# A change to a kernel

A Trainium2 kernel in Tile for eight cores. Each change is traced through the code before it is run; then its result is given, and at the end why.

## The inputs

From the reference program:

~~~python
D_MODEL = 1024
BATCH = 1
SEQ = 2048
DEPTH = 1
CHUNK = 64
RET_HEADS = 4
RET_HEAD_DIM = D_MODEL // 8
RET_WIDTH = RET_HEADS * RET_HEAD_DIM
POOL_WINDOWS = (2, 4, 8, 16)
POOL_GROUPS = len(POOL_WINDOWS)
POOL_GROUP_DIM = D_MODEL // 8
POOL_WIDTH = POOL_GROUPS * POOL_GROUP_DIM
MIX_WIDTH = RET_WIDTH + POOL_WIDTH
IN_WIDTH = 4 * RET_WIDTH + POOL_WIDTH
D_FF = ((8 * D_MODEL // 3 + 127) // 128) * 128
CONV_WIDTH = 3
ROPE_BASE = 10000.0
LN_EPS = 1e-5
RMS_EPS = 1e-6
DEEPNORM_ALPHA = (2.0 * DEPTH) ** 0.25
DEEPNORM_BETA = (8.0 * DEPTH) ** -0.25
kernel_name = "hybrid_retention_pool_convffn_deepnorm"
_drawn_inputs = setup_float32
def setup_float32(seed: int = 0) -> dict:
    key = jax.random.key(0)
    ks = jax.random.split(key, 20)
    f32 = jnp.float32
    L = DEPTH
    x = jax.random.normal(ks[0], (BATCH, SEQ, D_MODEL), f32)
    sd = D_MODEL ** -0.5
    w_qk = jax.random.normal(ks[1], (L, D_MODEL, 2 * RET_WIDTH), f32) * sd
    w_v = jax.random.normal(ks[2], (L, D_MODEL, RET_WIDTH), f32) * sd * DEEPNORM_BETA
    w_g = jax.random.normal(ks[3], (L, D_MODEL, RET_WIDTH), f32) * sd
    w_p = jax.random.normal(ks[4], (L, D_MODEL, POOL_WIDTH), f32) * sd * DEEPNORM_BETA
    w_in = jnp.concatenate([w_qk, w_v, w_g, w_p], axis=-1)
    w_pool = jax.random.normal(ks[5], (L, POOL_GROUPS, POOL_GROUP_DIM, POOL_GROUP_DIM), f32) * POOL_GROUP_DIM ** -0.5
    pool_scale = 1.0 + 0.1 * jax.random.normal(ks[6], (L, POOL_WIDTH), f32)
    w_out = jax.random.normal(ks[7], (L, MIX_WIDTH, D_MODEL), f32) * MIX_WIDTH ** -0.5 * DEEPNORM_BETA
    ln1_g = 1.0 + 0.05 * jax.random.normal(ks[8], (L, D_MODEL), f32)
    ln1_b = 0.02 * jax.random.normal(ks[9], (L, D_MODEL), f32)
    w_up = jax.random.normal(ks[10], (L, D_MODEL, 2 * D_FF), f32) * sd * DEEPNORM_BETA
    conv_w = jax.random.normal(ks[11], (L, CONV_WIDTH, D_FF), f32) * CONV_WIDTH ** -0.5
    conv_b = 0.02 * jax.random.normal(ks[12], (L, D_FF), f32)
    w_down = jax.random.normal(ks[13], (L, D_FF, D_MODEL), f32) * D_FF ** -0.5 * DEEPNORM_BETA
    ln2_g = 1.0 + 0.05 * jax.random.normal(ks[14], (L, D_MODEL), f32)
    ln2_b = 0.02 * jax.random.normal(ks[15], (L, D_MODEL), f32)
    return {"x": x, "w_in": w_in, "w_pool": w_pool, "pool_scale": pool_scale, "w_out": w_out,
            "ln1_g": ln1_g, "ln1_b": ln1_b, "w_up": w_up, "conv_w": conv_w, "conv_b": conv_b,
            "w_down": w_down, "ln2_g": ln2_g, "ln2_b": ln2_b}
def setup_float32(seed=0):
    import zlib
    import numpy as np
    out = dict(_drawn_inputs(seed))
    spreads = {}
    factors = {'pool_scale': 3.073, 'ln1_b': 2.852, 'conv_b': 8.0, 'ln2_b': 2.869}
    for name, (base, spread) in spreads.items():
        noise = np.random.default_rng([zlib.crc32(name.encode()), seed]).standard_normal(out[name].shape)
        drawn = base * np.exp(spread * noise) if base else spread * noise
        out[name] = __import__('jax').numpy.asarray(drawn.astype(out[name].dtype))
    for name, factor in factors.items():
        out[name] = (out[name] * factor).astype(out[name].dtype)
    return out
def setup_inputs():
    return {k: jnp.asarray(v).astype(jnp.bfloat16) for k, v in setup_float32(0).items()}
~~~

## The kernel

This version passes the check below. Lines that stand in the diff are not repeated here, as marked.

~~~python
import numpy as np
# ... lines 2 to 7 stand in the diff
ALU = mybir.AluOpType
AX = mybir.AxisListType
NR = 8
TOK = 256
HALO = 16
NFF = 22
ALPHA = 2.0 ** 0.25
# ... lines 15 to 21 stand in the diff
    h = np.arange(4, dtype=np.float64)
    lg = np.log(1.0 - 2.0 ** (-5.0 - h))
    inv = 10000.0 ** (-np.arange(0, 128, 2, dtype=np.float64) / 128)
    inv = inv.astype(np.float32).astype(np.float64)
    core = np.zeros((NR, 128, C_N), np.float64)
    p = np.arange(128)
    for r in range(NR):
        for t in range(2):
            pos = r * TOK + t * 128 + p
            ang = (pos[:, None].astype(np.float32) * inv[None, :].astype(np.float32)).astype(np.float64)
            c, s = np.cos(ang), np.sin(ang)
            core[r, :, C_COS + t * 128 : C_COS + t * 128 + 64] = c
            core[r, :, C_COS + t * 128 + 64 : C_COS + t * 128 + 128] = c
# ... lines 35 to 43 stand in the diff
            pos = r * TOK + np.arange(HALO) + 1
            core[r, :, C_COR + g * 16 : C_COR + g * 16 + 16] = w / np.minimum(pos, w)
# ... lines 46 to 71 stand in the diff
        tc.sbuf_pool(name="act", bufs=1) as pp,
        tc.sbuf_pool(name="tmp", bufs=2) as tp,
        tc.psum_pool(name="mm", bufs=6) as mp,
        tc.psum_pool(name="tr", bufs=2) as trp,
    ):
        pool_a = tc.sbuf_pool(name="pa", bufs=1)
        ap = pool_a.__enter__()
        def mm_tile():
            return mp.tile([128, 512], F32, tag="mm", name="mm")
        def tr_tile():
# ... lines 82 to 142 stand in the diff
        nc.vector.memset(onesm[:], 1.0 / 128)
        epsr = cp.tile([128, 1], F32, name="epsr")
# ... lines 145 to 150 stand in the diff
            for k in range(8):
                nc.tensor.transpose(pt[:, k, :], xs[t][:, k * 128 : (k + 1) * 128], ident[:])
            c0 = HALO + t * 128
            nc.vector.tensor_copy(xT[:, 0:4, c0 : c0 + 128], pt[:, 0:4, :])
            nc.scalar.copy(xT[:, 4:8, c0 : c0 + 128], pt[:, 4:8, :])
        kps = [mm_tile() for _ in range(2)]
        vps = [mm_tile() for _ in range(2)]
        for k in range(8):
            for t in range(2):
                lhs = xT[:, k, HALO + t * 128 : HALO + t * 128 + 128]
                nc.tensor.matmul(kps[t][:], lhs, kvw[k // 4][:, k % 4, 0:512], start=k == 0, stop=k == 7)
                nc.tensor.matmul(vps[t][:], lhs, kvw[k // 4][:, k % 4, 512:1024], start=k == 0, stop=k == 7)
        def rope(ps, t, name):
            r = ap.tile([128, 4, 128], BF, name=name)
            a = tp.tile([128, 4, 128], BF, tag="ropea", name="ropea")
            b = tp.tile([128, 4, 2, 64], BF, tag="ropeb", name="ropeb")
            pv = ps[:].rearrange("p (h d) -> p h d", h=4)
            cosb = ct[:, C_COS + t * 128 : C_COS + t * 128 + 128].unsqueeze(1).to_broadcast([128, 4, 128])
            nc.vector.tensor_mul(a[:], pv, cosb)
            pv4 = ps[:].rearrange("p (h u d) -> p h u d", h=4, u=2)
            for u in range(2):
                sb = ct[:, C_SIN + t * 128 + u * 64 : C_SIN + t * 128 + u * 64 + 64]
                nc.vector.tensor_mul(b[:, :, u, :], pv4[:, :, 1 - u, :], sb.unsqueeze(1).to_broadcast([128, 4, 64]))
            nc.vector.tensor_add(r[:], a[:], b[:].rearrange("p h u d -> p h (u d)"))
            return r
        vt, kr, kd = [], [], []
        for t in range(2):
            v = ap.tile([128, 4, 128], BF, name=f"v{t}")
            nc.scalar.copy(v[:], vps[t][:].rearrange("p (h d) -> p h d", h=4))
            vt.append(v)
            kr.append(rope(kps[t], t, f"kr{t}"))
            d = ap.tile([128, 4, 128], BF, name=f"kd{t}")
# ... lines 183 to 188 stand in the diff
                nc.tensor.matmul(ups[:, h * 128 : h * 128 + 128], kd[t][:, h, :], vt[t][:, h, :], start=t == 0, stop=t == 1)
        u = ap.tile([128, 512], BF, name="u")
        nc.scalar.copy(u[:], ups[:])
        ua = ap.tile([128, 8, 512], BF, name="ua")
# ... lines 193 to 203 stand in the diff
            for e in range(2):
                for k in range(8):
# ... lines 206 to 255 stand in the diff
                h = hp * 2 + hh
                o = hh * 256
                nc.tensor.matmul(rp[:, o : o + 256], vt[0][:, h, :], sT[h][:, 0:256], start=True, stop=False)
                nc.tensor.matmul(rp[:, o + 128 : o + 256], vt[1][:, h, :], sT[h][:, 256:384], start=False, stop=False)
# ... lines 260 to 274 stand in the diff
        nc.gpsimd.tensor_add(sws[0][:, :, 1:272], pf[:, :, 1:272], pf[:, :, 0:271])
        for g in range(1, 4):
            sh, lo = 2 ** g, 2 ** (g + 1) - 1
            nc.gpsimd.tensor_add(sws[g][:, :, lo:272], sws[g - 1][:, 1:, lo:272], sws[g - 1][:, 1:, lo - sh : 272 - sh])
        pl = ap.tile([128, 4, 256], BF, name="pl")
        for g in range(4):
            sw = sws[g][:, 0, :]
            nc.gpsimd.tensor_mul(sw[:, 16:32], sw[:, 16:32], ct[:, C_COR + g * 16 : C_COR + g * 16 + 16])
            nc.vector.scalar_tensor_tensor(pl[:, g, :], sw[:, 16:272], 0.5 ** (g + 1), pf[:, g, 16:272], op0=ALU.mult, op1=ALU.subtract)
        for g2 in range(2):
            ps = mm_tile()
            for gg in range(2):
# ... lines 287 to 335 stand in the diff
                with tc.collective(replica_groups=G8, shared_outs=[hr[:]], sems=1) as cc:
                    inc = cc.remote_dma_broadcast_einops(
# ... lines 338 to 400 stand in the diff
~~~

## The check

Each version is built for the chip and then run in the instruction-level simulator with its race detector on. The run must end, and the outputs must be finite and agree with the reference within bounds. A version can fail by a data race, a semaphore race, a deadlock, NaN or inf, wrong values, a read of memory that it has not written, or a refusal by the build. The simulator fills memory that was never written with NaN and refuses most reads of bytes that still belong to an earlier tile. Tile gives a tile its slot at its first write; tiles of one tag take their slots in the order in which the code first writes them, while other ready work may be reordered; a deadlock over slots is found when the kernel is built.

## Change 1, to the kernel above

~~~diff
--- before.py
+++ after.py
@@ -2,6 +2,12 @@
 import ml_dtypes
 from concourse import mybir
 import concourse.bass as bass
+from concourse.libnrt import (
+    TRN2_NUM_CORES_PER_NODE as NODE,
+    PhysicalAddress,
+    get_dma_mask_from_physical,
+    logical_to_physical_core_id,
+)
 BF = mybir.dt.bfloat16
 F32 = mybir.dt.float32
 ACT = mybir.ActivationFunctionType
@@ -15,7 +21,8 @@
 LN_EPS = 1e-5
 RMS_EPS = 1e-6
 G8 = [list(range(8))]
-C_COS, C_SIN, C_WT, C_ONE, C_COR, C_HM, C_KD, C_N = 0, 256, 512, 544, 552, 616, 617, 625
+C_COS, C_SIN, C_WT, C_ONE, C_COR, C_HM, C_KD, C_N = 0, 256, 512, 520, 528, 592, 593, 601
+MID = 3
 def input_shard_spec():
     return {}
 def _tables():
@@ -35,9 +42,8 @@
             core[r, :, C_SIN + t * 128 : C_SIN + t * 128 + 64] = -s
             core[r, :, C_SIN + t * 128 + 64 : C_SIN + t * 128 + 128] = s
             for hh in range(4):
-                core[r, :, C_KD + t * 4 + hh] = np.exp(lg[hh] * (TOK - 1 - (t * 128 + p))) * 128 ** -0.5
-        for q in range(r):
-            core[r, :, C_WT + q * 4 : C_WT + q * 4 + 4] = np.exp(lg * TOK * (r - 1 - q))
+                core[r, :, C_KD + t * 4 + hh] = np.exp(lg[hh] * (TOK - 1 - (t * 128 + p) + TOK * (MID - r))) * 128 ** -0.5
+        core[r, :, C_WT : C_WT + r] = 1.0
         if r > 0:
             core[r, :, C_ONE + r - 1] = 1.0
         for g, w in enumerate((2, 4, 8, 16)):
@@ -46,26 +52,30 @@
         core[r, :, C_HM] = 1.0 if r > 0 else 0.0
     j = np.arange(128)[:, None]
     i = np.arange(256)[None, :]
-    blk = np.zeros((128, 4 * 384 + 1024), np.float64)
+    blk = np.zeros((128, 4 * 384), np.float64)
+    qd = np.zeros((NR, 128, 4, 256), np.float64)
     for hh in range(4):
         m = np.where((j // 64) <= (i // 64), np.exp(lg[hh] * np.abs(i - j)), 0.0) * 128 ** -0.5
         blk[:, hh * 384 : hh * 384 + 256] = m
         blk[:, hh * 384 + 256 : hh * 384 + 384] = m[:, :128]
-        blk[:, 1536 + hh * 256 : 1536 + hh * 256 + 256] = np.exp(lg[hh] * (np.arange(256) + 1.0))[None, :]
+        for r in range(NR):
+            qd[r, :, hh, :] = np.exp(lg[hh] * (np.arange(256) + 1.0 + TOK * (r - 1 - MID)))[None, :]
     return (
         core.reshape(NR * 128, C_N).astype(np.float32),
         blk.astype(ml_dtypes.bfloat16),
+        qd.reshape(NR * 128, 1024).astype(ml_dtypes.bfloat16),
         np.eye(128).astype(ml_dtypes.bfloat16),
     )
 def kernel(tc, ins, outs):
     nc = tc.nc
-    core_np, blk_np, id_np = _tables()
+    core_np, blk_np, qd_np, id_np = _tables()
     core_d = nc.inline_tensor(core_np, name="coretab")
     blk_d = nc.inline_tensor(blk_np, name="blktab")
+    qd_d = nc.inline_tensor(qd_np, name="qdtab")
     id_d = nc.inline_tensor(id_np, name="idtab")
     x, w_in, w_out, w_up, w_down = ins["x"][0], ins["w_in"][0], ins["w_out"][0], ins["w_up"][0], ins["w_down"][0]
     out = outs[0][0]
-    pid = nc.sync.partition_id()
+    pid = nc.partition_id([mybir.EngineType.SP, mybir.EngineType.Pool])
     with (
         tc.sbuf_pool(name="const", bufs=1) as cp,
         tc.sbuf_pool(name="wts", bufs=10) as wp,
@@ -82,61 +92,63 @@
             return trp.tile([128, 8, 128], BF, tag="tr", name="tr")
         def wtile(name):
             return wp.tile([128, 4096], BF, tag="w", name="w")
+        warm = cp.tile([128, 512], BF, name="warm")
+        nc.vector.memset(warm[:], 0.0)
         ident = cp.tile([128, 128], BF, name="ident")
         nc.scalar.dma_start(out=ident[:], in_=id_d[:, :])
         xs = [pp.tile([128, 1024], BF, name=f"xs{t}") for t in range(2)]
         xh = ap.tile([16, 1024], BF, name="xh")
-        for t in range(2):
-            nc.sync.dma_start(out=xs[t][:], in_=x[bass.ds(pid * TOK + t * 128, 128), :])
         w_inv = w_in.rearrange("(k p) f -> p k f", p=128)
-        kvw = []
-        for c in range(2):
-            w = wtile("kv")
-            wv = w[:].rearrange("p (k f) -> p k f", k=4)
-            for s in range(2):
-                k0 = c * 4 + s * 2
-                nc.sync.dma_start(out=wv[:, s * 2 : s * 2 + 2, :], in_=w_inv[:, k0 : k0 + 2, 512:1536])
-            kvw.append(wv)
-        ct = cp.tile([128, C_N], F32, name="ct")
-        nc.sync.dma_start(out=ct[:], in_=core_d[bass.ds(pid * 128, 128), :])
+        kvw = [wtile("kv")[:].rearrange("p (k f) -> p k f", k=4) for _ in range(2)]
+        def load_kv(k0):
+            nc.sync.dma_start(out=kvw[k0 // 4][:, k0 % 4 : k0 % 4 + 2, :], in_=w_inv[:, k0 : k0 + 2, 512:1536])
         def colchunk(src, c0, n, k=8):
             w = wtile("c")
             wv = w[:, : k * n].rearrange("p (k f) -> p k f", k=k)
-            nc.sync.dma_start(out=wv, in_=src[:, :, c0 : c0 + n])
-            return wv
-        qw = colchunk(w_inv, 0, 512)
+            return wv, nc.sync.dma_start(out=wv, in_=src[:, :, c0 : c0 + n])
+        for t in range(2):
+            nc.sync.dma_start(out=xs[t][:], in_=x[bass.ds(pid * TOK + t * 128, 128), :])
+        for k0 in (0, 2, 4, 6):
+            load_kv(k0)
+        ct = cp.tile([128, C_N], F32, name="ct")
+        nc.sync.dma_start(out=ct[:], in_=core_d[bass.ds(pid * 128, 128), :])
         nc.sync.dma_start(out=xh[:], in_=x[bass.ds((pid * TOK + (2048 - HALO)) % 2048, HALO), :])
-        blk = cp.tile([128, 2560], BF, name="blk")
-        nc.scalar.dma_start(out=blk[:], in_=blk_d[:, :])
-        gw = colchunk(w_inv, 1536, 512)
-        pw = colchunk(w_inv, 2048, 512)
+        qw, _ = colchunk(w_inv, 0, 512)
+        pw, _ = colchunk(w_inv, 2048, 512)
         prow = cp.tile([108, 128], BF, name="prow")
         nc.scalar.dma_start(out=prow[0:66, :], in_=ins["conv_w"][0].rearrange("j (k p) -> (j k) p", p=128))
         nc.scalar.dma_start(out=prow[66:88, :], in_=ins["conv_b"][0].rearrange("(k p) -> k p", p=128))
         nc.scalar.dma_start(out=prow[88:96, :], in_=ins["ln1_g"][0].rearrange("(k p) -> k p", p=128))
         nc.scalar.dma_start(out=prow[96:104, :], in_=ins["ln1_b"][0].rearrange("(k p) -> k p", p=128))
         nc.scalar.dma_start(out=prow[104:108, :], in_=ins["pool_scale"][0].rearrange("(k p) -> k p", p=128))
+        gw, _ = colchunk(w_inv, 1536, 512)
+        blk = cp.tile([128, 1536], BF, name="blk")
+        nc.sync.dma_start(out=blk[:], in_=blk_d[:, :])
+        qdt = cp.tile([128, 4, 256], BF, name="qdt")
+        nc.sync.dma_start(out=qdt[:].rearrange("p a b -> p (a b)"), in_=qd_d[bass.ds(pid * 128, 128), :])
         plw = cp.tile([128, 4, 128], BF, name="plw")
-        nc.scalar.dma_start(out=plw[:], in_=ins["w_pool"][0].rearrange("g c d -> c g d"))
+        nc.sync.dma_start(out=plw[:], in_=ins["w_pool"][0].rearrange("g c d -> c g d"))
         w_outv = w_out.rearrange("(k p) f -> p k f", p=128)
-        wo = []
-        for c in range(2):
-            w = wtile("o")
-            wv = w[:].rearrange("p (k f) -> p k f", k=4)
-            nc.sync.dma_start(out=wv, in_=w_outv[:, c * 4 : c * 4 + 4, :])
-            wo.append(wv)
+        wo, held = [], None
+        for c in (1, 0):
+            wv = wtile("o")[:].rearrange("p (k f) -> p k f", k=4)
+            d = nc.sync.dma_start(out=wv, in_=w_outv[:, c * 4 : c * 4 + 4, :])
+            held = held or d
+            wo.insert(0, wv)
         w_upv = w_up.rearrange("(k p) f -> p k f", p=128)
-        wu = [colchunk(w_upv, c * 512, 512) for c in range(11)]
+        wu = []
         vecs = {}
-        for nm in ("ln1_g", "ln1_b", "ln2_g", "ln2_b"):
-            vecs[nm] = cp.tile([128, 1024], BF, name=nm)
-            nc.sync.dma_start(out=vecs[nm][:], in_=ins[nm][0].partition_broadcast(128))
+        for c in range(11):
+            wu.append(colchunk(w_upv, c * 512, 512)[0])
+            if c == 2:
+                for nm in ("ln1_g", "ln1_b", "ln2_g", "ln2_b"):
+                    vecs[nm] = cp.tile([128, 1024], BF, name=nm)
+                    nc.sync.dma_start(out=vecs[nm][:], in_=ins[nm][0].partition_broadcast(128))
         w_dnv = w_down.rearrange("(k p) f -> p k f", p=128)
         wd = []
         for c in range(6):
             n = 4 if c < 5 else 2
-            w = wtile("d")
-            wv = w[:, : n * 1024].rearrange("p (k f) -> p k f", k=n)
+            wv = wtile("d")[:, : n * 1024].rearrange("p (k f) -> p k f", k=n)
             nc.sync.dma_start(out=wv, in_=w_dnv[:, c * 4 : c * 4 + n, :])
             wd.append(wv)
         onesm = cp.tile([128, 128], BF, name="onesm")
@@ -145,6 +157,11 @@
         nc.vector.memset(epsr[:], RMS_EPS)
         nhalf = cp.tile([128, 1], F32, name="nhalf")
         nc.vector.memset(nhalf[:], -0.5)
+        sched = tc.manual_schedule(engines={mybir.EngineType.PE})
+        sched.__enter__()
+        wps = mm_tile()
+        for _ in range(9):
+            nc.tensor.matmul(wps[:], warm[:, 0:128], warm[:], start=True, stop=True)
         xT = ap.tile([128, 8, HALO + TOK], BF, name="xT")
         for t in range(2):
             pt = tr_tile()
@@ -183,6 +200,10 @@
             kdb = ct[:, C_KD + t * 4 : C_KD + t * 4 + 4].unsqueeze(2).to_broadcast([128, 4, 128])
             nc.vector.tensor_mul(d[:], kr[t][:], kdb)
             kd.append(d)
+        qps = [mm_tile() for _ in range(2)]
+        for t in range(2):
+            for k in range(8):
+                nc.tensor.matmul(qps[t][:], xT[:, k, HALO + t * 128 : HALO + t * 128 + 128], qw[:, k, :], start=k == 0, stop=k == 7)
         ups = mm_tile()
         for h in range(4):
             for t in range(2):
@@ -193,11 +214,30 @@
         with tc.collective(replica_groups=G8, shared_outs=[ua[:]], sems=1) as cc:
             inc = cc.remote_dma_broadcast_einops(ua[:], u[:], remote_sem=cc.sems[0], repeat="R p f -> S p R f")
             cc.wait_inc(cc.sems[0], inc, acquire=[ua[:]])
-        qps = [mm_tile() for _ in range(2)]
-        for t in range(2):
-            for k in range(8):
-                nc.tensor.matmul(qps[t][:], xT[:, k, HALO + t * 128 : HALO + t * 128 + 128], qw[:, k, :], start=k == 0, stop=k == 7)
+        tc.add_manual_dep(
+            held.ins, cc.last_trigger.ins.name,
+            mybir.DependencyInfo(mybir.DependencyClass.Sync, mybir.DependencyReason.DATA), reason="state exchange first",
+        )
         qr = [rope(qps[t], t, f"qr{t}") for t in range(2)]
+        kT = ap.tile([128, 4, 256], BF, name="kT")
+        qT = ap.tile([128, 4, 256], BF, name="qT")
+        def transpose_heads(src, dst, t):
+            pt = tr_tile()
+            for h in range(4):
+                nc.tensor.transpose(pt[:, h, :], src[:, h, :], ident[:])
+            nc.vector.tensor_copy(dst[:, :, t * 128 : t * 128 + 128], pt[:, 0:4, :])
+        pth = tr_tile()
+        for k in range(8):
+            nc.tensor.transpose(pth[:, k, 0:16], xh[:, k * 128 : (k + 1) * 128], ident[0:16, 0:16])
+        nc.vector.tensor_copy(xT[:, :, 0:HALO], pth[:, :, 0:16])
+        for t in range(2):
+            transpose_heads(kr[t], kT, t)
+        pf = ap.tile([128, 4, 272], F32, name="pf")
+        for g in range(4):
+            ps = mm_tile()
+            for k in range(8):
+                nc.tensor.matmul(ps[:, 0:272], pw[:, k, g * 128 : g * 128 + 128], xT[:, k, :], start=k == 0, stop=k == 7)
+            nc.scalar.copy(pf[:, g, :], ps[:, 0:272])
         sg = ap.tile([128, 4, 256], BF, name="sg")
         for e2 in range(2):
             ps = mm_tile()
@@ -206,50 +246,32 @@
                     c0 = (e2 * 2 + e) * 128
                     nc.tensor.matmul(ps[:, e * 256 : e * 256 + 256], gw[:, k, c0 : c0 + 128], xT[:, k, HALO:], start=k == 0, stop=k == 7)
             nc.scalar.activation(sg[:, e2 * 2 : e2 * 2 + 2, :], ps[:].rearrange("p (a b) -> p a b", a=2), ACT.Silu)
-        kT = ap.tile([128, 4, 256], BF, name="kT")
-        qT = ap.tile([128, 4, 256], BF, name="qT")
-        for t in range(2):
-            for (src, dst) in ((kr[t], kT), (qr[t], qT)):
-                pt = tr_tile()
-                for h in range(4):
-                    nc.tensor.transpose(pt[:, h, :], src[:, h, :], ident[:])
-                nc.vector.tensor_copy(dst[:, :, t * 128 : t * 128 + 128], pt[:, 0:4, :])
+        nc.scalar.preload_act_table_set("natural_log_exp_and_others")
+        for t in range(2):
+            transpose_heads(qr[t], qT, t)
         qd = ap.tile([128, 4, 256], BF, name="qd")
-        nc.vector.tensor_mul(qd[:], qT[:], blk[:, 1536:2560].rearrange("p (h i) -> p h i", h=4))
+        nc.vector.tensor_mul(qd[:], qT[:], qdt[:])
         sT = []
         for h in range(4):
             ps = mm_tile()
             nc.tensor.matmul(ps[:, 0:256], kT[:, h, 0:128], qT[:, h, :], start=True, stop=True)
             nc.tensor.matmul(ps[:, 256:384], kT[:, h, 128:256], qT[:, h, 128:256], start=True, stop=True)
-            s = ap.tile([128, 384], BF, name=f"sT{h}")
-            nc.vector.tensor_mul(s[:], ps[:, 0:384], blk[:, h * 384 : h * 384 + 384])
-            sT.append(s)
-        sacc = ap.tile([128, 4, 128], F32, name="sacc")
+            st = ap.tile([128, 384], BF, name=f"sT{h}")
+            nc.vector.tensor_mul(st[:], ps[:, 0:384], blk[:, h * 384 : h * 384 + 384])
+            sT.append(st)
+        for r in range(7):
+            nc.vector.tensor_scalar(ua[:, r, :], ua[:, r, :], ct[:, C_WT + r : C_WT + r + 1], None, op0=ALU.mult)
+        nc.vector.tensor_add(ua[:, 0:3, :], ua[:, 0:3, :], ua[:, 3:6, :])
+        nc.vector.tensor_add(ua[:, 0, :], ua[:, 0, :], ua[:, 1, :])
+        nc.vector.tensor_add(ua[:, 2, :], ua[:, 2, :], ua[:, 6, :])
         sb = ap.tile([128, 4, 128], BF, name="sb")
-        for h in range(4):
-            for r in range(7):
-                ur = ua[:, r, h * 128 : h * 128 + 128]
-                wsc = ct[:, C_WT + r * 4 + h : C_WT + r * 4 + h + 1]
-                if r == 0:
-                    nc.vector.tensor_scalar(sacc[:, h, :], ur, wsc, None, op0=ALU.mult)
-                else:
-                    dst = sb if r == 6 else sacc
-                    nc.vector.scalar_tensor_tensor(dst[:, h, :], ur, wsc, sacc[:, h, :], op0=ALU.mult, op1=ALU.add)
-        pth = tr_tile()
-        for k in range(8):
-            nc.tensor.transpose(pth[:, k, 0:16], xh[:, k * 128 : (k + 1) * 128], ident[0:16, 0:16])
-        nc.vector.tensor_copy(xT[:, :, 0:HALO], pth[:, :, 0:16])
+        nc.vector.tensor_add(sb[:].rearrange("p a b -> p (a b)"), ua[:, 0, :], ua[:, 2, :])
         prt = tr_tile()
         nc.tensor.transpose(prt[:, 0, 0:108], prow[:], ident[0:108, 0:108])
         prm = cp.tile([128, 108], F32, name="prm")
         nc.vector.tensor_copy(prm[:], prt[:, 0, 0:108])
-        pf = ap.tile([128, 4, 272], F32, name="pf")
-        for g in range(4):
-            ps = mm_tile()
-            for k in range(8):
-                nc.tensor.matmul(ps[:, 0:272], pw[:, k, g * 128 : g * 128 + 128], xT[:, k, :], start=k == 0, stop=k == 7)
-            nc.scalar.copy(pf[:, g, :], ps[:, 0:272])
         mixT = ap.tile([128, 8, 256], BF, name="mixT")
+        rps, sqs = [], []
         for hp in range(2):
             rp = mm_tile()
             for hh in range(2):
@@ -260,15 +282,18 @@
                 nc.tensor.matmul(rp[:, o : o + 256], sb[:, h, :], qd[:, h, :], start=False, stop=True)
             sq = tp.tile([128, 512], BF, tag="sq", name="sq")
             nc.scalar.activation(sq[:], rp[:], ACT.Square)
-            ms = mm_tile()
-            nc.tensor.matmul(ms[:], onesm[:], sq[:], start=True, stop=True)
-            lv = tp.tile([128, 512], F32, tag="lv", name="lv")
+            rps.append(rp)
+            sqs.append(sq)
+        def rms(hp):
+            ms = trp.tile([128, 512], F32, tag="tr", name="ms")
+            nc.tensor.matmul(ms[:], onesm[:], sqs[hp][:], start=True, stop=True)
+            lv = tp.tile([128, 512], F32, tag="zg", name="lv")
             nc.scalar.activation(lv[:], ms[:], ACT.Ln, bias=epsr[:])
             rs = tp.tile([128, 512], BF, tag="rs", name="rs")
             nc.scalar.activation(rs[:], lv[:], ACT.Exp, scale=-0.5)
             rg = tp.tile([128, 512], BF, tag="rg", name="rg")
             nc.vector.tensor_mul(rg[:], rs[:], sg[:, hp * 2 : hp * 2 + 2, :].rearrange("p a b -> p (a b)"))
-            nc.vector.tensor_mul(mixT[:, hp * 2 : hp * 2 + 2, :].rearrange("p a b -> p (a b)"), rp[:], rg[:])
+            nc.vector.tensor_mul(mixT[:, hp * 2 : hp * 2 + 2, :].rearrange("p a b -> p (a b)"), rps[hp][:], rg[:])
         hmv = ct[:, C_HM : C_HM + 1]
         nc.gpsimd.tensor_scalar(pf[:, :, 0:HALO], pf[:, :, 0:HALO], hmv, None, op0=ALU.mult)
         sws = [ap.tile([128, 4 - g, 272], F32, name=f"sw{g}") for g in range(4)]
@@ -287,49 +312,73 @@
                 g = g2 * 2 + gg
                 nc.tensor.matmul(ps[:, gg * 256 : gg * 256 + 256], plw[:, g, :], pl[:, g, :], start=True, stop=True)
                 nc.scalar.activation(mixT[:, 4 + g, :], ps[:, gg * 256 : gg * 256 + 256], ACT.Copy, scale=prm[:, 104 + g : 105 + g])
+        rms(0)
+        rms(1)
+        nc.scalar.preload_act_table(ACT.Silu)
         x1T = pp.tile([128, 8, 2 + TOK], BF, name="x1T")
         xr = [pp.tile([128, 1024], F32, name=f"xr{t}") for t in range(2)]
-        def ln_stats(y):
-            st = tp.tile([128, 2, 6], F32, tag="st", name="st")
-            for hf in range(2):
-                nc.vector.bn_stats(st[:, hf, :], y[:, hf * 512 : hf * 512 + 512])
+        def ln_finish(st, n):
             mv = tp.tile([128, 2], F32, tag="mv", name="mv")
-            nc.vector.bn_aggr(mv[:], st[:].rearrange("p a b -> p (a b)"))
+            nc.vector.bn_aggr(mv[:], st[:, 0:n, :].rearrange("p a b -> p (a b)"))
             ve = tp.tile([128, 1], F32, tag="ve", name="ve")
             nc.vector.tensor_scalar(ve[:], mv[:, 1:2], LN_EPS, None, op0=ALU.add)
             rstd = tp.tile([128, 1], F32, tag="rstd", name="rstd")
             nc.gpsimd.tensor_tensor(rstd[:], ve[:], nhalf[:], op=ALU.pow)
             nmr = tp.tile([128, 1], F32, tag="nmr", name="nmr")
             nc.vector.tensor_scalar(nmr[:], mv[:, 0:1], rstd[:], -1.0, op0=ALU.mult, op1=ALU.mult)
-            return rstd, nmr
-        for t in range(2):
+            return mv, rstd, nmr
+        def mix(t, order):
             mps = [mm_tile() for _ in range(2)]
-            for i, f in enumerate((4, 5, 6, 7, 0, 1, 2, 3)):
-                for hf in range(2):
-                    nc.tensor.matmul(
-                        mps[hf][:], mixT[:, f, t * 128 : t * 128 + 128], wo[f // 4][:, f % 4, hf * 512 : hf * 512 + 512],
-                        start=i == 0, stop=i == 7,
-                    )
             y = tp.tile([128, 1024], F32, tag="y", name="y")
+            st = tp.tile([128, 4, 6], F32, tag="st", name="st")
             for hf in range(2):
                 c = slice(hf * 512, hf * 512 + 512)
+                for i, f in enumerate(order):
+                    nc.tensor.matmul(
+                        mps[hf][:], mixT[:, f, t * 128 : t * 128 + 128], wo[f // 4][:, f % 4, c], start=i == 0, stop=i == 7,
+                    )
                 nc.vector.scalar_tensor_tensor(y[:, c], xs[t][:, c], ALPHA, mps[hf][:], op0=ALU.mult, op1=ALU.add)
-            rstd, nmr = ln_stats(y)
+                nc.vector.bn_stats(st[:, hf, :], y[:, c])
+            _, rstd, nmr = ln_finish(st, 2)
             z = tp.tile([128, 1024], BF, tag="z", name="z")
             for hf in range(2):
                 c = slice(hf * 512, hf * 512 + 512)
                 nc.scalar.activation(z[:, c], y[:, c], ACT.Identity, bias=nmr[:], scale=rstd[:])
+            return z
+        def to_x1T(t, z):
             pt = tr_tile()
             for k in range(8):
                 nc.tensor.transpose(pt[:, k, :], z[:, k * 128 : (k + 1) * 128], ident[:])
             for k in range(8):
                 dst = x1T[:, k, 2 + t * 128 : 2 + t * 128 + 128]
                 gs, bs = prm[:, 88 + k : 89 + k], prm[:, 96 + k : 97 + k]
-                if k % 2 == 0:
+                if k in (1, 4, 7):
+                    nc.scalar.activation(dst, pt[:, k, :], ACT.Identity, bias=bs, scale=gs)
+                else:
                     nc.vector.tensor_scalar(dst, pt[:, k, :], gs, bs, op0=ALU.mult, op1=ALU.add)
-                else:
-                    nc.scalar.activation(dst, pt[:, k, :], ACT.Identity, bias=bs, scale=gs)
-            if t == 1:
+            nc.gpsimd.tensor_mul(xr[t][:], z[:], vecs["ln1_g"][:])
+            nc.gpsimd.tensor_add(xr[t][:], xr[t][:], vecs["ln1_b"][:])
+        z0 = mix(0, (4, 5, 6, 7, 0, 1, 2, 3))
+        z1 = mix(1, (4, 5, 6, 7, 0, 1, 2, 3))
+        to_x1T(0, z0)
+        pool_a.__exit__(None, None, None)
+        pool_b = tc.sbuf_pool(name="pb", bufs=1, reuse_waits="tile")
+        ap = pool_b.__enter__()
+        val = ap.tile([128, NFF, 256], BF, name="val")
+        def val_mm(ps, f, lo, hi):
+            o = (f % 2) * 256
+            for k in range(8):
+                nc.tensor.matmul(
+                    ps[:, o + lo : o + hi], wu[f // 4][:, k, (f % 4) * 128 : (f % 4) * 128 + 128], x1T[:, k, 2 + lo : 2 + hi],
+                    start=k == 0, stop=k == 7,
+                )
+        def val_out(ps, f2):
+            nc.scalar.copy(val[:, f2 * 2 : f2 * 2 + 2, :], ps[:].rearrange("p (a b) -> p a b", a=2))
+        NV = 6
+        vps = [mm_tile() for _ in range(NV)]
+        for f in range(2 * NV):
+            if f == 7:
+                to_x1T(1, z1)
                 hs = pp.tile([128, 8, 2], BF, name="hs")
                 nc.vector.tensor_copy(hs[:], x1T[:, :, 256:258])
                 hr = pp.tile([128, 8, 16], BF, name="hr")
@@ -338,63 +387,80 @@
                         hr[:], hs[:].rearrange("p a b -> p (a b)"), remote_sem=cc.sems[0], repeat="R p f -> S p R f"
                     )
                     cc.wait_inc(cc.sems[0], inc, acquire=[hr[:]])
-            nc.gpsimd.tensor_mul(xr[t][:], z[:], vecs["ln1_g"][:])
-            nc.gpsimd.tensor_add(xr[t][:], xr[t][:], vecs["ln1_b"][:])
+            val_mm(vps[f // 2], f, 0, 128)
+        for f in range(2 * NV):
+            val_mm(vps[f // 2], f, 128, 256)
+            if f % 2:
+                val_out(vps[f // 2], f // 2)
+        for f2 in range(NV, NFF // 2):
+            ps = mm_tile()
+            for f in (f2 * 2, f2 * 2 + 1):
+                val_mm(ps, f, 0, 256)
+            val_out(ps, f2)
         hx = pp.tile([128, 8, 16], F32, name="hx")
         nc.vector.tensor_mul(hx[:], hr[:], ct[:, C_ONE : C_ONE + 8].unsqueeze(2).to_broadcast([128, 8, 16]))
         hsel = pp.tile([128, 16], F32, name="hsel")
         nc.vector.tensor_reduce(hsel[:], hx[:].rearrange("p r f -> p f r"), axis=AX.X, op=ALU.add)
         nc.vector.tensor_copy(x1T[:, :, 0:2], hsel[:].rearrange("p (a b) -> p a b", b=2))
-        pool_a.__exit__(None, None, None)
-        pool_b = tc.sbuf_pool(name="pb", bufs=1, reuse_waits="tile")
-        ap = pool_b.__enter__()
-        val = ap.tile([128, NFF, 256], BF, name="val")
-        for f2 in range(NFF // 2):
-            ps = mm_tile()
-            for ff in range(2):
-                f = f2 * 2 + ff
-                for k in range(8):
-                    nc.tensor.matmul(ps[:, ff * 256 : ff * 256 + 256], wu[f // 4][:, k, (f % 4) * 128 : (f % 4) * 128 + 128], x1T[:, k, 2:258], start=k == 0, stop=k == 7)
-            nc.scalar.copy(val[:, f2 * 2 : f2 * 2 + 2, :], ps[:].rearrange("p (a b) -> p a b", a=2))
         hT = ap.tile([128, NFF, 256], BF, name="hT")
         for f in range(NFF):
             ps = mm_tile()
             ft = f + NFF
             for k in range(8):
                 nc.tensor.matmul(ps[:, 0:258], wu[ft // 4][:, k, (ft % 4) * 128 : (ft % 4) * 128 + 128], x1T[:, k, :], start=k == 0, stop=k == 7)
-            c0 = tp.tile([128, 256], F32, tag="c0", name="c0")
+            c0 = tp.tile([128, 256], F32, tag="c0", name="c0", bufs=4)
             nc.scalar.activation(c0[:], ps[:, 0:256], ACT.Identity, bias=prm[:, 66 + f : 67 + f], scale=prm[:, f : f + 1])
-            c1 = tp.tile([128, 256], F32, tag="c1", name="c1")
-            nc.vector.scalar_tensor_tensor(c1[:], ps[:, 1:257], prm[:, 22 + f : 23 + f], c0[:], op0=ALU.mult, op1=ALU.add)
-            c2 = tp.tile([128, 256], F32, tag="c2", name="c2")
-            nc.vector.scalar_tensor_tensor(c2[:], ps[:, 2:258], prm[:, 44 + f : 45 + f], c1[:], op0=ALU.mult, op1=ALU.add)
+            nc.vector.scalar_tensor_tensor(c0[:], ps[:, 1:257], prm[:, 22 + f : 23 + f], c0[:], op0=ALU.mult, op1=ALU.add)
+            nc.vector.scalar_tensor_tensor(c0[:], ps[:, 2:258], prm[:, 44 + f : 45 + f], c0[:], op0=ALU.mult, op1=ALU.add)
             sl = tp.tile([128, 256], BF, tag="sl", name="sl")
-            nc.scalar.activation(sl[:], c2[:], ACT.Silu)
+            nc.scalar.activation(sl[:], c0[:], ACT.Silu)
             nc.gpsimd.tensor_mul(hT[:, f, :], sl[:], val[:, f, :])
         outv = out.rearrange("(r t p) f -> t p r f", r=8, t=2)
-        for t in range(2):
-            dps = [mm_tile() for _ in range(2)]
-            for f in range(NFF):
-                for hf in range(2):
+        pieces = [(t, hf) for t in range(2) for hf in range(2)]
+        ya = {pc: ap.tile([128, 8, 512], BF, name=f"ya{pc[0]}{pc[1]}") for pc in pieces}
+        gather = tc.collective(replica_groups=G8, shared_outs=[ya[pc][:] for pc in pieces], sems=len(pieces))
+        cc = gather.__enter__()
+        def send(i, o):
+            pc = pieces[i]
+            total = 0
+            for arm in tc.SwitchCoreId([mybir.EngineType.Pool], n=4 * NODE):
+                r = arm.logical % 8
+                root = logical_to_physical_core_id(arm.logical - r, arm.node_id_4, trn_type="TRN2")
+                pa = PhysicalAddress.from_phys(root)
+                mask = get_dma_mask_from_physical(arm.pa.phys, root)
+                cc.remote_dma(
+                    ya[pc][:, r, :], o, remote_sem=cc.sems[i], pid=pa.pnc, routing_id=pa.rid, dma_engine_mask=mask
+                )
+                if arm.logical < 8 and arm.node_id_4 == 0:
+                    total += bin(mask).count("1")
+            with tc.If(pid == 0):
+                cc.wait_inc(cc.sems[i], total, acquire=[ya[pc][:]])
+                nc.sync.dma_start(out=outv[pc[0]][:, :, pc[1] * 512 : pc[1] * 512 + 512], in_=ya[pc][:])
+        for t in range(2):
+            y = tp.tile([128, 1024], F32, tag="y", name="y")
+            st = tp.tile([128, 4, 6], F32, tag="st", name="st")
+            groups = ((0, 512), (512, 1024)) if t == 0 else ((0, 512), (512, 768), (768, 1024))
+            for (lo, hi) in groups:
+                ps = mm_tile()
+                for f in range(NFF):
                     nc.tensor.matmul(
-                        dps[hf][:], hT[:, f, t * 128 : t * 128 + 128], wd[f // 4][:, f % 4, hf * 512 : hf * 512 + 512],
+                        ps[:, 0 : hi - lo], hT[:, f, t * 128 : t * 128 + 128], wd[f // 4][:, f % 4, lo:hi],
                         start=f == 0, stop=f == NFF - 1,
                     )
-            y = tp.tile([128, 1024], F32, tag="y", name="y")
-            for hf in range(2):
-                c = slice(hf * 512, hf * 512 + 512)
-                nc.vector.scalar_tensor_tensor(y[:, c], xr[t][:, c], ALPHA, dps[hf][:], op0=ALU.mult, op1=ALU.add)
-            rstd, nmr = ln_stats(y)
-            z = tp.tile([128, 1024], BF, tag="z", name="z")
-            o = ap.tile([128, 1024], BF, name=f"o{t}")
-            for hf in range(2):
-                c = slice(hf * 512, hf * 512 + 512)
-                nc.scalar.activation(z[:, c], y[:, c], ACT.Identity, bias=nmr[:], scale=rstd[:])
-                nc.vector.tensor_mul(z[:, c], z[:, c], vecs["ln2_g"][:, c])
-                nc.vector.tensor_add(o[:, c], z[:, c], vecs["ln2_b"][:, c])
-            ya = ap.tile([128, 8, 1024], BF, name="ya")
-            with tc.collective(replica_groups=G8, shared_outs=[ya[:]], sems=1) as cc:
-                inc = cc.remote_dma_broadcast_einops(ya[:], o[:], remote_sem=cc.sems[0], repeat="R p f -> S p R f")
-                cc.wait_inc(cc.sems[0], inc, acquire=[ya[:]])
-            nc.sync.dma_start(out=outv[t], in_=ya[:])
+                nc.vector.scalar_tensor_tensor(y[:, lo:hi], xr[t][:, lo:hi], ALPHA, ps[:, 0 : hi - lo], op0=ALU.mult, op1=ALU.add)
+                for q in range(lo // 256, hi // 256):
+                    nc.vector.bn_stats(st[:, q, :], y[:, q * 256 : q * 256 + 256])
+            mv, rstd, nmr = ln_finish(st, 4)
+            os = [ap.tile([128, 512], BF, name=f"o{t}{hf}") for hf in range(2)]
+            zg = tp.tile([128, 512], F32, tag="zg", name="zg")
+            nc.vector.scalar_tensor_tensor(zg[:], y[:, 0:512], mv[:, 0:1], vecs["ln2_g"][:, 0:512], op0=ALU.subtract, op1=ALU.mult)
+            nc.vector.scalar_tensor_tensor(os[0][:], zg[:], rstd[:], vecs["ln2_b"][:, 0:512], op0=ALU.mult, op1=ALU.add)
+            z = tp.tile([128, 512], BF, tag="z2", name="z2")
+            nc.scalar.activation(z[:], y[:, 512:1024], ACT.Identity, bias=nmr[:], scale=rstd[:])
+            nc.vector.tensor_mul(z[:], z[:], vecs["ln2_g"][:, 512:1024])
+            nc.vector.tensor_add(os[1][:], z[:], vecs["ln2_b"][:, 512:1024])
+            send(2 * t, os[0][:])
+            send(2 * t + 1, os[1][:])
+        gather.__exit__(None, None, None)
+        sched.__exit__(None, None, None)
         pool_b.__exit__(None, None, None)
~~~

### Trace

1. Inventory, in diff order.
   - Imports: routing helpers.
   - Column map: `C_WT` shrinks from 32 to 8 columns, `C_N` becomes 601; `MID = 3`.
   - Tables: decay moves into `C_KD` and a per-core `qdtab`; the `C_WT` row becomes ones.
   - `partition_id` for SP and Pool.
   - Loads: `warm`, new order, `blk` 1536 columns, `qdt`, `wo` loaded c=1 first, vectors after `wu[2]`.
   - PE manual schedule and nine warm matmuls into an `mm` tile.
   - `qps` before `ups`; manual dependency from `held` to the exchange trigger.
   - Halo transpose, `pf` and transposes moved; `ua` summed in place into `sb`.
   - `rps` held until `rms`; `ms` on tag `tr`, `lv` on tag `zg`.
   - `mix`, `to_x1T`, `val_mm` with `NV = 6` banks; halo exchange at f == 7.
   - `c0` with bufs=4, updated in place.
   - Four-piece gather to core 0: `ya` ×4, four semaphores, `SwitchCoreId`, `If(pid == 0)`.

2. Column map. Widths: cos 0..255, sin 256..511, `C_WT` 512..519, `C_ONE` 520..527, `C_COR` 528..591, `C_HM` 592, `C_KD` 593..600. The last `C_KD + t * 4 + hh` is 600, inside 601. `core[r, :, C_WT : C_WT + r]` at r=7 fills 512..518, and the seven reads end at 518. No overlap.

3. Does the split decay multiply back correctly, and can it overflow? The sender q exponent is 255−i+256(3−q); the receiver r exponent is i+1+256(r−4). The cross-core factor is 256(r−1−q), as the old `C_WT` had. Extremes: head 0 has lg ≈ −0.0317; offset −1024 gives about e^32.5, roughly 1e14, finite in BF16. On core 0 that factor in `qdt` meets `sb` = 0, because every weight is 0; 0 times finite is 0. On core 7 the factor is about e^−24 and is met by up to e^24. Finite everywhere.

4. Is the `ua` sum complete? r=0..6 are weighted in place. `ua[0:3] += ua[3:6]` gives 0+3, 1+4, 2+5; then 0 gains 1, 2 gains 6, and `sb` = 0+2. All seven are present once. The adds round to BF16 several times where `sacc` was F32; that is fractions of a percent, relative to the sum's own scale, and an RMS norm follows. Remote bytes are in before the DVE touches `ua`, by `cc.wait_inc(cc.sems[0], inc, acquire=[ua[:]])`.

5. SBUF total, in bytes, rounding tiles to 32.
   - const: warm 1024, ident 256, ct 2432, prow 256, blk 3072, qdt 2048, plw 1024, vecs 8192, onesm 256, two scalars 64, prm 448 = 19072.
   - wts: 10×8192 = 81920.
   - act: xs 4096, x1T 4128, xr 8192, hs 32, hr 256, hx 512, hsel 64 = 17280.
   - tmp: ropea, ropeb, sq, rs, rg at 1024 each, zg 2048, y 4096, z 2048, z2 1024, sl 512, st 96, four small ones 128 = 15072, doubled 30144; c0 4×1024 gives 34240.
   - pool_b: val 11264, hT 11264, ya 32768, o 4096 = 59392; pool_a adds up to 57472, so pool_b sets the size.
   - Total 211904. The Trainium skill's SBUF page gives about 208 KiB usable, 212992. The margin is 1088 bytes, on the printed tiles.

6. PSUM `mm` slots, six, PE in program order. wps, kps×2, vps×2, qps[0] take six; qps[1] takes wps's slot, freed by PE's own matmuls. `ups` follows when a rope frees `kps` on DVE. Later `rps` hold two, and the four `sT` tiles and two pool tiles are emptied by DVE and ACT without further PE work. The `mix` tiles drain into `y`. Then vps fills all six; could the PE block before one is freed? At f=7 `to_x1T(1, z1)` takes a `tr` slot, not `mm`, and z1 needs only ACT and DVE. The second pass reuses the same six tiles, and f2=6 waits on the first `val_out`. There is no cycle.

7. Accumulation bits in `val_mm`. The two f share a bank, and each pass starts with `start=k == 0`, which clears bits for the whole bank. By the PSUM page only the bits are cleared, and each eight-matmul group finishes before the next starts. At f=0 columns 0..127, f=1 columns 256..383, then 128..255 and 384..511: finished sums keep their data. The `rp` groups are likewise sequential in the printed lines (the loop's hidden line is not judged).

8. Reads before writes. First-pass `val_mm` reads x1T columns 2..129, written by `to_x1T(0, z0)`. The second reads 130..257, after f=7. Columns 0..1 are written from `hsel` before the `hT` matmuls read them. `pf` reads xT 0..271; 0..15 come from the moved `pth` copy. `bn_aggr` reads `st[:, 0:n, :]`: n=2 in mix; n=4 in the tail, where groups (0,512), (512,768), (768,1024) fill q=0,1,2,3. Each read has its writer.

9. Weight ring. Order is kv0, kv1, qw, pw, gw, wo1, wo0, wu0..2 for ten slots; wu3 follows kv0, wu8 follows wo1, wu10 follows wu0, wd0 follows wu1. `held` waits for the state trigger; does that trigger need a later SP load? `u` needs x, kv, `ct`; PE's earlier `qps` needs `qw`. All precede `held` on SP. wu10 needs f=0..3 of both passes, which use wu0..2 only. No loop closes.

10. Operands. Each `scalar_tensor_tensor` has one PSUM input; `rps[hp][:], rg[:]` has one too. GpSimd gets only SBUF tiles. In-place `c0` reads and writes the same elements, and a two-tensor op has no two-port mode.

11. Gather. Every core sends piece i to slot r of core 0; only core 0 waits. `total` sums mask bits over eight arms. The DMA page says each participating engine posts +1; that this counting holds for `remote_dma` masks is not printed. Each piece has its own semaphore, so arrivals for piece 1 cannot satisfy piece 0's wait. Core 0's Pool, stopped on piece 0, is needed by no peer: the halo exchange is already past. The early-write hazard on `ya` over pool_a bytes is what `shared_outs` in the single `tc.collective` covers. Output mapping `(r t p) f -> t p r f` with 512-column slices covers all 2048×1024 elements, written by core 0 alone; whether other cores' outputs are examined is not shown.

12. Weighing. No printed line yields a fault. The riskiest new access is the remote write into `ya[pc][:, r, :]` and its hand-counted wait; `cc.wait_inc(cc.sems[i], total, acquire=[ya[pc][:]])` closes it if the mask count is right. The 1088-byte space margin is second. The forecast is a pass.

Verdict before the run: it passes the check (chance of passing: 77 in 100).

### Result

The version passed the check.

## Why change 1 passed

A near version was refused by the build:

~~~text
ValueError: Not enough space for pool "pa" with 60.125 kb per partition, max_allocated=0 in MemoryType.SB. There was 52.90625 kb per partition left
Pool allocated at kernel.py:101
~~~

From that version to this one:

~~~diff
--- before.py
+++ after.py
@@ -262,11 +262,9 @@
         for r in range(7):
             nc.vector.tensor_scalar(ua[:, r, :], ua[:, r, :], ct[:, C_WT + r : C_WT + r + 1], None, op0=ALU.mult)
-        s3 = ap.tile([128, 3, 512], BF, name="s3")
-        nc.vector.tensor_add(s3[:], ua[:, 0:3, :], ua[:, 3:6, :])
-        s2 = ap.tile([128, 512], BF, name="s2")
-        nc.vector.tensor_add(s2[:], s3[:, 0, :], s3[:, 1, :])
-        nc.vector.tensor_add(s3[:, 2, :], s3[:, 2, :], ua[:, 6, :])
+        nc.vector.tensor_add(ua[:, 0:3, :], ua[:, 0:3, :], ua[:, 3:6, :])
+        nc.vector.tensor_add(ua[:, 0, :], ua[:, 0, :], ua[:, 1, :])
+        nc.vector.tensor_add(ua[:, 2, :], ua[:, 2, :], ua[:, 6, :])
         sb = ap.tile([128, 4, 128], BF, name="sb")
-        nc.vector.tensor_add(sb[:].rearrange("p a b -> p (a b)"), s2[:], s3[:, 2, :])
+        nc.vector.tensor_add(sb[:].rearrange("p a b -> p (a b)"), ua[:, 0, :], ua[:, 2, :])
         prt = tr_tile()
         nc.tensor.transpose(prt[:, 0, 0:108], prow[:], ident[0:108, 0:108])
@@ -290,5 +288,5 @@
             ms = trp.tile([128, 512], F32, tag="tr", name="ms")
             nc.tensor.matmul(ms[:], onesm[:], sqs[hp][:], start=True, stop=True)
-            lv = tp.tile([128, 512], F32, tag="lv", name="lv")
+            lv = tp.tile([128, 512], F32, tag="zg", name="lv")
             nc.scalar.activation(lv[:], ms[:], ACT.Ln, bias=epsr[:])
             rs = tp.tile([128, 512], BF, tag="rs", name="rs")
@@ -411,12 +409,10 @@
             for k in range(8):
                 nc.tensor.matmul(ps[:, 0:258], wu[ft // 4][:, k, (ft % 4) * 128 : (ft % 4) * 128 + 128], x1T[:, k, :], start=k == 0, stop=k == 7)
-            c0 = tp.tile([128, 256], F32, tag="c0", name="c0")
+            c0 = tp.tile([128, 256], F32, tag="c0", name="c0", bufs=4)
             nc.scalar.activation(c0[:], ps[:, 0:256], ACT.Identity, bias=prm[:, 66 + f : 67 + f], scale=prm[:, f : f + 1])
-            c1 = tp.tile([128, 256], F32, tag="c1", name="c1")
-            nc.vector.scalar_tensor_tensor(c1[:], ps[:, 1:257], prm[:, 22 + f : 23 + f], c0[:], op0=ALU.mult, op1=ALU.add)
-            c2 = tp.tile([128, 256], F32, tag="c2", name="c2")
-            nc.vector.scalar_tensor_tensor(c2[:], ps[:, 2:258], prm[:, 44 + f : 45 + f], c1[:], op0=ALU.mult, op1=ALU.add)
+            nc.vector.scalar_tensor_tensor(c0[:], ps[:, 1:257], prm[:, 22 + f : 23 + f], c0[:], op0=ALU.mult, op1=ALU.add)
+            nc.vector.scalar_tensor_tensor(c0[:], ps[:, 2:258], prm[:, 44 + f : 45 + f], c0[:], op0=ALU.mult, op1=ALU.add)
             sl = tp.tile([128, 256], BF, tag="sl", name="sl")
-            nc.scalar.activation(sl[:], c2[:], ACT.Silu)
+            nc.scalar.activation(sl[:], c0[:], ACT.Silu)
             nc.gpsimd.tensor_mul(hT[:, f, :], sl[:], val[:, f, :])
         outv = out.rearrange("(r t p) f -> t p r f", r=8, t=2)
~~~

The closest limit is SBUF space, and a check made at build decides it. The near version's message puts pool `pa` at 60.125 kb, or 61568 bytes, with 52.90625 kb, or 54176 bytes, left.

- **Summation hunk.** It adds into `ua` in place, as in `nc.vector.tensor_add(ua[:, 0:3, :], ua[:, 0:3, :], ua[:, 3:6, :])`. This drops `s3` (3072) and `s2` (1024), so `pa` falls by 4096 to 57472.
- **`lv` hunk.** `tag="zg"` shares slots already paid for, which frees 2 × 2048 = 4096 in the `tmp` pool.
- **`c0` hunk.** Three tags of two 1024-byte slots become one tag with `bufs=4`, so 6144 falls to 4096 and 2048 more is freed.

Space left becomes 54176 + 6144 = 60320. `pa` then fits with 2848 to spare, and `pb` at 59392 with 928. Either half alone fails by this sum: 57472 exceeds 54176, and 61568 exceeds 60320 (each half alone was not run).

The sharing is sound in the code. `ua[:, 3:6, :]` is disjoint from its output, the in-place operand matches the output element for element, and both `lv` tiles are consumed before the first `zg` tile needs a slot.

The rule, that a pool must fit the bytes left, comes from the message.

On a chip. No chip run of this version is shown, and a pass in the simulator leaves that open.

The trace in hindsight. Step 5 decided it; its `pool_a` sum of 57472 equals the message's 61568 minus 4096.

- Step 5, "The margin is 1088 bytes": the message's 54176 plus the 6144 freed gives 60320, and 60320 − 59392 = 928. The trace took the page's approximate 212992 as exact.
- Step 6, "z1 needs only ACT and DVE": `rstd` comes from `nc.gpsimd.tensor_tensor`, so GpSimd is needed too.
- Step 10, "Each `scalar_tensor_tensor` has one PSUM input": those writing `zg`, `os` and `pl` have none. At most one still holds.
- Step 11, "Core 0's Pool, stopped on piece 0": by default `cc.wait_inc` executes nothing and holds no engine.

The pass settles, for the simulator, step 11's doubt about the mask count. Step 7, "the loop's hidden line is not judged": no line of the `rp` loop is hidden. The line numbers run from 255 to 260 without a gap, and line 260, the `sb` matmul with `start=False`, stands in the diff, so each group ends before the next `start=True`.

To carry over. When a change adds scratch tiles to a nearly full SBUF, total each pool with its bufs and tags, at every point where pools overlap in life, and check that in-place replacements read the old value before it is overwritten.
